# A change to a kernel

A Trainium2 kernel in raw Bass. Each change is traced through the code before it is run; then its result is given, and at the end why.

## The inputs

From the reference program:

~~~python
D_MODEL = 1024
BATCH = 1
SEQ = 256
DEPTH = 1
NSA_HEADS = 8
NSA_KV_GROUPS = 2
NSA_HPG = NSA_HEADS // NSA_KV_GROUPS
NSA_HEAD_DIM = 64
CMP_BLOCK = 32
CMP_STRIDE = 16
CMP_HIDDEN = 256
SLC_BLOCK = 64
SLC_TOPK = 16
WINDOW = 512
Q_BLOCK = 128
GDN_HEADS = 4
GDN_HEAD_DIM = 128
GDN_CONV = 4
GDN_CHUNK = 64
N_EXPERTS = 32
TOP_K = 4
D_EXPERT = 1024
SWIGLU_LIMIT = 7.0
SWIGLU_ALPHA = 1.702
MOE_ROW_BLOCK = 256
EPS = 1e-6
NEG = -1e30
NSA_WIDTH = NSA_HEADS * NSA_HEAD_DIM
NSA_KV_WIDTH = NSA_KV_GROUPS * NSA_HEAD_DIM
GDN_WIDTH = GDN_HEADS * GDN_HEAD_DIM
MIX_WIDTH = NSA_WIDTH + GDN_WIDTH
IN_SPLITS = (NSA_WIDTH, NSA_KV_WIDTH, NSA_KV_WIDTH, NSA_KV_WIDTH, NSA_KV_WIDTH, NSA_KV_WIDTH,
             NSA_KV_WIDTH, 3 * NSA_HEADS, 3 * GDN_WIDTH, GDN_WIDTH, GDN_HEADS, GDN_HEADS)
IN_WIDTH = sum(IN_SPLITS)
kernel_name = 'hybrid_nsa_gdn_moe_block'
~~~

The reference program's inputs, by name, type and shape:

~~~text
x: float32 [1, 256, 1024]
attn_norm_g: float32 [1, 1024]
w_in: float32 [1, 1024, 3360]
nsa_q_norm_g: float32 [1, 64]
nsa_kc_norm_g: float32 [1, 64]
nsa_ks_norm_g: float32 [1, 64]
nsa_kw_norm_g: float32 [1, 64]
cmp_k_pos: float32 [1, 32, 64]
cmp_k_w1: float32 [1, 2048, 256]
cmp_k_b1: float32 [1, 256]
cmp_k_w2: float32 [1, 256, 64]
cmp_k_b2: float32 [1, 64]
cmp_v_pos: float32 [1, 32, 64]
cmp_v_w1: float32 [1, 2048, 256]
cmp_v_b1: float32 [1, 256]
cmp_v_w2: float32 [1, 256, 64]
cmp_v_b2: float32 [1, 64]
nsa_out_norm_g: float32 [1, 512]
gdn_conv_w: float32 [1, 4, 1536]
gdn_a_log: float32 [1, 4]
gdn_dt_bias: float32 [1, 4]
gdn_out_norm_g: float32 [1, 128]
w_out: float32 [1, 1024, 1024]
ffn_norm_g: float32 [1, 1024]
router_w: float32 [1, 1024, 32]
router_b: float32 [1, 32]
exp_w_gate: float32 [1, 32, 1024, 1024]
exp_b_gate: float32 [1, 32, 1024]
exp_w_up: float32 [1, 32, 1024, 1024]
exp_b_up: float32 [1, 32, 1024]
exp_w_down: float32 [1, 32, 1024, 1024]
exp_b_down: float32 [1, 32, 1024]
~~~

## The kernel

This version passes the check below. Parts that the changes do not touch are left out, as marked.

~~~python
from contextlib import ExitStack
import concourse.bass as bass
from concourse import mybir
F32 = mybir.dt.float32
I32 = mybir.dt.int32
ACT = mybir.ActivationFunctionType
ALU = mybir.AluOpType
AX = mybir.AxisListType
P = 128
SEQ = 256
D = 1024
T2 = SEQ // P
# ... lines 13 to 17 left out
NE = 32
# ... lines 19 to 21 left out
SLOTS = 10
PAIRS = NE // 2
BODY = 5
LAPS = 6
SINGLY = 24
TURNS = (PAIRS - 1) // BODY
CHUNKS = 12
# ... lines 29 to 31 left out
C_ID = 0
# ... lines 33 to 61 left out
LAST_USER = {("qkv", 1): "q0", ("qkv", 3): "q1", ("qkv", 5): "q2", ("uc", 1): "c", ("ub", 1): "b", ("ua", 1): "a",
# ... lines 63 to 69 left out
assert len(EXPERT_RING) == SLOTS and CHUNKS * BODY == SLOTS * LAPS and 1 + BODY * TURNS == PAIRS
def slab_plan():
    uses, landed, plan = [0] * SLOTS, [0] * SLOTS, {}
    for i, name in enumerate(SLABS):
        s = i % FRONT_SLOTS
        landed[s] += 16 * PIECES.get(name, 1)
        plan[name] = (s, landed[s], uses[s])
        uses[s] += 1
    for name, s in REGIONS.items():
        plan[name] = (s, 0, 0)
        uses[s] += 1
    return plan, uses, landed
# ... lines 82 to 84 left out
def pe_front_order():
# ... lines 86 to 88 left out
    for i, (t, b, g) in enumerate(attn_steps()):
        if i == 3:
            j += [("nat", 0, 1), ("nat", 1, 1), ("qT", 1), ("kT", 1)]
        elif i == 5:
            j += [("xT", 0, 1), ("xT", 1, 1), ("kk", 0), ("kk", 1), ("nat", 0, 0), ("nat", 1, 0)]
        elif i == 6:
            j += [("cmpT",)]
        elif i == 7:
# ... lines 97 to 119 left out
def bank_plan():
    used, plan, turn = [0] * 8, {}, 0
    for job in pe_front_order():
        if job[0] == "OT":
            b = 6 + job[1]
        elif job in BANKS:
# ... lines 126 to 129 left out
        plan[job] = (b, used[b])
        used[b] += 1
    return plan
def hybrid_block(nc, a, out):
    slab, front_uses, front_landed = slab_plan()
    bank = bank_plan()
# ... lines 136 to 141 left out
    with ctx:
# ... lines 143 to 145 left out
        def sem(name):
            if name not in sems:
                sems[name] = ctx.enter_context(nc.semaphore(name))
            return sems[name]
# ... lines 150 to 180 left out
        ident = marks[:, C_ID:C_ID + P]
# ... lines 182 to 269 left out
        m_hT = [nsa[:, 512:1024], nsa[:, 1024:1536]]
        m_g = nsa[:, 1536:2048]
        m_sg = nsa[:, 2048:2560]
        m_gs = m_g
        m_uc = nsa[:, 2560:3072]
        m_act = m_sg
        m_aT = nsa[:, 3072:3584]
        m_y = nsa[:, 3584:4608]
# ... lines 278 to 282 left out
        ps = [ctx.enter_context(nc.psum_tensor(f"bank{b}", [P, 512], F32)) for b in range(8)]
        bG, bU, bA, bT1, bT2, bD, bS0, bS1 = ps
        scatter_bank = ((bS0, bT2), (bS1, bT1))
# ... lines 286 to 289 left out
        def ringv(s):
            return late[s] if s in late else ring[:, PLACE[s] * 4096:(PLACE[s] + 1) * 4096]
        def pairv(s):
            return nsa[:, 6144:] if s in late else ring[:, PLACE[s] * 4096:(PLACE[s] + 2) * 4096]
        def signal_of(job):
            if job in LAST_USER:
                s, _, uses = slab[LAST_USER[job]]
                return freed[s], uses + 1
# ... lines 298 to 307 left out
        def chunk(r, turn, j):
            k = j % SLOTS
            s = EXPERT_RING[k]
            lap = r * ((6 * NE + SLOTS - 1 - k) // SLOTS) + turn * LAPS + j // SLOTS
            return s, lap + front_uses[s], lap * 16 + (front_landed[s] + 16)
        def second_half(j):
            k = j % SLOTS
            s = EXPERT_RING[k]
            n = j // SLOTS + 1 if j < SINGLY else len([i for i in range(SINGLY) if i % SLOTS == k]) + 1
            return front_landed[s] + 16 * n
# ... lines 318 to 323 stand in the diff
            return ap.rearrange("p a b -> p (a b)")
        w_in = a["w_in"][0]
        wi = w_in.rearrange("(c p) n -> p c n", p=P)
        w_out = a["w_out"][0]
        wexp = [a[n][0].rearrange("e (p h c) f -> e h p (c f)", h=2, p=P)
                for n in ("exp_w_gate", "exp_w_up", "exp_w_down")]
        whole = [a[n][0].rearrange("e (p r) f -> e p (r f)", p=P) for n in ("exp_w_gate", "exp_w_up", "exp_w_down")]
        def rows_of_runs(v):
            return v.rearrange("p (q h c) -> p h c q", h=2, c=4)
        def place_of_runs(v):
# ... lines 334 to 336 left out
        def _(sp):
            cols = {"q0": 1304, "q1": 1816, "q2": 2328, "b": 512, "a": 0, "z": 2840}
            def load(name):
                s, _, uses = slab[name]
                if uses > 0:
                    sp.wait_ge(freed[s], uses)
                dst = ringv(s)
                v = dst.rearrange("p (c n) -> p c n", c=KC)
                if name in cols:
                    sp.dma_start(v, wi[:, :, cols[name]:cols[name] + 512]).then_inc(landed[s], 16)
                elif name == "c":
                    sp.dma_start(v[:, :, 0:280], wi[:, :, 1024:1304]).then_inc(landed[s], 16)
                    sp.dma_start(v[:, :, 280:288], wi[:, :, 3352:3360]).then_inc(landed[s], 16)
                elif name in ("w1k", "w1v"):
                    src = a["cmp_k_w1" if name == "w1k" else "cmp_v_w1"][0]
                    sp.dma_start(dst.rearrange("p (j n) -> p j n", j=16),
                                 src.rearrange("(j p) n -> p j n", p=P)).then_inc(landed[s], 16)
                elif name == "wo_gdn":
                    sp.dma_start(dst.rearrange("p (k n) -> p k n", k=4),
                                 w_out[512:1024, :].rearrange("(k p) n -> p k n", p=P)).then_inc(landed[s], 16)
                else:
                    v = w_out[0:512, :].rearrange("(g k d) n -> g d k n", g=2, k=4)
                    for g in range(2):
                        sp.dma_start(dst[64 * g:64 * g + 64, :].rearrange("p (k n) -> p k n", k=4),
                                     v[g]).then_inc(landed[s], 16)
            def row(lo, n, name, signal, part=(0, P), table=bc):
                sp.dma_start(table[part[0]:part[0] + part[1], lo:lo + n],
                             a[name][0].partition_broadcast(part[1])).then_inc(sem(signal), 16)
            xi = a["x"][0].rearrange("(t p) d -> t p d", p=P)
            sp.dma_start(xt[:, 0, :], xi[0]).then_inc(sem("x0_landed"), 16)
            sp.dma_start(gv[0:KC, :], a["attn_norm_g"][0].rearrange("(c p) -> c p", p=P)).then_inc(sem("gain_landed"), 16)
            sp.dma_start(marks[:, :], a["const_table"][:, 0:C_ONE]).then_inc(sem("ident_landed"), 16)
            sp.dma_start(xt[:, 1, :], xi[1]).then_inc(sem("x1_landed"), 16)
# ... lines 370 to 373 left out
            sp.dma_start(cst[:, C_ONE:], a["const_table"][:, C_ONE:]).then_inc(sem("const_landed"), 16)
            sp.dma_start(vec[V_CONV:V_CONV + 48, :],
                         a["gdn_conv_w"][0].rearrange("j (m p) -> (j m) p", p=P)).then_inc(sem("vec_landed"), 16)
            sp.dma_start(vec[V_OUTG:V_OUTG + 4, :].rearrange("k (g d) -> k g d", g=2),
                         a["nsa_out_norm_g"][0].rearrange("(g k d) -> k g d", g=2, k=4)).then_inc(sem("vec_landed"), 16)
            for v, nm in enumerate(("cmp_k_pos", "cmp_v_pos")):
                sp.dma_start(vec[V_POS + 16 * v:V_POS + 16 * v + 16, :].rearrange("j (i d) -> j i d", i=2),
                             a[nm][0].rearrange("(j i) d -> j i d", i=2)).then_inc(sem("vec_landed"), 16)
            sp.dma_start(vec[V_FG:V_FG + 8, :],
# ... lines 383 to 396 left out
            for v, nm in enumerate(("cmp_k_w2", "cmp_v_w2")):
                sp.dma_start(w2[:, 2 * v * DH:2 * (v + 1) * DH].rearrange("p (j n) -> p j n", j=2),
                             a[nm][0].rearrange("(j p) n -> p j n", p=P)).then_inc(sem("w2_landed"), 16)
            sp.dma_start(rw[:, :].rearrange("p (c n) -> p c n", c=KC),
                         a["router_w"][0].rearrange("(c p) n -> p c n", p=P)).then_inc(sem("rw_landed"), 16)
            sp.dma_start(g2, a["ffn_norm_g"][0].rearrange("(p h c) -> p h c", h=2, c=4)).then_inc(sem("gain2_landed"), 16)
            for i, nm in enumerate(("exp_b_down", "exp_b_gate", "exp_b_up")):
                sp.dma_start(btab[NE * i:NE * (i + 1), :], a[nm][0]).then_inc(sem("btab_landed"), 16)
            for name in SLABS[5:]:
                load(name)
            def halves(r, turn, lo, hi):
                for j in range(lo, hi):
                    s, uses, _ = chunk(r, turn, j)
                    sp.wait_ge(freed[s], uses)
                    sp.dma_start(ringv(s), wexp[j % 6 // 2][turn * (2 * BODY) + j // 6, j % 2]).then_inc(landed[s], 16)
            def chunks(r, turn, lo, hi):
                for j in range(lo, hi, 2):
                    s, uses, _ = chunk(r, turn, j + 1)
# ... lines 415 to 433 stand in the diff
                    sp.wait_ge(sem("added"), 4 * (PAIRS - 1) + 2 * hf + t + 1)
                    sp.dma_start(oo[t][:, 512 * hf:512 * hf + 512], xt[:, t, 512 * hf:512 * hf + 512])\
                        .then_inc(sem("out_written"), 16)
            sp.wait_ge(sem("counts_ready"), 1)
            most = sp.value_load(cnt_i[0:1, 0:1], min_val=0, max_val=SEQ)
            with sp.Fori(1, ROUNDS) as r:
                with sp.If(most > r * CAP):
                    chunks(r, 0, 0, CHUNKS)
                    with sp.Fori(0, TURNS) as turn:
                        chunks(r, turn, CHUNKS, CHUNKS * (BODY + 1))
                    sp.wait_ge(sem("added"), (r + 1) * (4 * PAIRS))
                    sp.wait_ge(sem("out_written"), (r + 3) * 16)
                    sp.dma_start(out[0].rearrange("(t p) d -> p t d", p=P), xt).then_inc(sem("out_written"), 16)
            sp.wait_ge(sem("out_written"), 4 * 16)
        @block.tensor
        def _(pe):
# ... lines 450 to 460 left out
            for _ in range(8):
# ... lines 462 to 465 left out
            done(pe.transpose(o[:, 0:KC], gv[0:KC, :], ident[0:KC, 0:KC]), ("gT",))
            def turn_x(t):
                for i in range(2):
                    pe.wait_ge(sem("h1_ready" if i else "h0_ready"), t + 1)
                    o = take(("hT", t, i))
                    for c in range(4):
                        m = pe.transpose(o[:, c * P:(c + 1) * P], h[:, t, (4 * i + c) * P:(4 * i + c + 1) * P], ident)
                    done(m, ("hT", t, i))
            def natural(job, t, name, n, between=None):
                s, val, _ = slab[name]
                w = ringv(s).rearrange("p (c n) -> p c n", c=KC)
# ... lines 477 to 485 left out
            def qkv(i):
                s, val, _ = slab[f"q{i // 2}"]
                w = ringv(s).rearrange("p (c n) -> p c n", c=KC)
# ... lines 489 to 496 left out
            def turn4(job, cols):
                o = take(job)
                for hd in range(4):
                    m = pe.transpose(o[:, hd * P:(hd + 1) * P], cols(hd), ident)
                done(m, job)
            def heads(job, lhs, rhs):
                o = take(job)
                for hd in range(4):
                    n = len(lhs)
                    for i in range(n):
                        m = pe.matmul(o[:, hd * P:(hd + 1) * P], lhs[i][:, hd, :], rhs[i][:, hd, :],
# ... lines 508 to 516 left out
            done(pe.transpose(o[:, 0:V_END], vec[0:V_END, :], ident[0:V_END, 0:V_END]), ("vecT",))
# ... lines 518 to 532 left out
            def turn_nsa(t):
# ... lines 534 to 536 left out
                for b in range(2):
                    m = pe.transpose(o[:, b * P:(b + 1) * P], two_heads(nrm[:, t, 8 + 2 * b:10 + 2 * b, :]), ident)
# ... lines 539 to 557 left out
            def values(p):
                t, b, _ = steps[2 * p]
# ... lines 560 to 566 left out
            def cmp_hidden():
                pe.wait_ge(sem("cx_ready"), 1)
                (sk, vk, _), (sv, vv, _) = slab["w1k"], slab["w1v"]
# ... lines 570 to 572 left out
                for j in range(8):
                    for hf in range(2):
                        for v, s in ((0, sk), (1, sv)):
                            row = 64 * v + 32 * hf
                            m = pe.matmul(o[row:row + 32, 0:256], two_heads(cx[:, v, 8 * hf + j]),
                                          ringv(s).rearrange("p (j n) -> p j n", j=16)[:, 8 * hf + j, :],
# ... lines 579 to 583 left out
            for i, (t, b, g) in enumerate(steps):
# ... lines 585 to 587 left out
                elif i == 5:
# ... lines 589 to 591 left out
                elif i == 6:
                    o = take(("cmpT",))
                    for v in range(2):
                        for tt in range(T2):
                            m = pe.transpose(o[:, v * SEQ + tt * P:v * SEQ + (tt + 1) * P],
                                             ub[:, tt, v * P:(v + 1) * P], ident)
                    done(m, ("cmpT",))
                elif i == 7:
# ... lines 600 to 632 left out
            def cmp_hidden_turned():
                pe.wait_ge(sem("hid_ready"), 1)
                o = take(("hidT",))
                for j in range(2):
                    m = pe.transpose(o[:, j * P:(j + 1) * P], hid[:, j * P:(j + 1) * P], ident)
# ... lines 638 to 647 left out
            def cmp_keys_turned():
                pe.wait_ge(sem("kcn_ready"), 1)
                o = take(("kcT",))
                done(pe.transpose(o[0:64, 0:64], kcn[0:64, :], ident[0:64, 0:64]), ("kcT",))
# ... lines 652 to 658 left out
            def cmp_weights(t):
                pe.wait_ge(sem("pc_ready"), t + 1)
                o = take(("pcT", t))
                for k in range(4):
                    m = pe.transpose(o[0:64, k * P:(k + 1) * P], two_heads(pc[:, k, :, :]), ident)
# ... lines 664 to 669 left out
            for lv in range(1, LEVELS):
# ... lines 671 to 676 left out
                elif lv == 3:
                    cmp_output()
                elif lv == 4:
                    cmp_keys_turned()
                elif lv == 6:
# ... lines 682 to 692 left out
                elif lv == 4:
# ... lines 694 to 702 left out
            def project(name, t, n):
                lo, sl = {"yg": (4, "wo_gdn"), "yn": (0, "wo_nsa")}[name]
                s, val, _ = slab[sl]
                w = ringv(s).rearrange("p (k n) -> p k n", k=4)
# ... lines 707 to 722 left out
            def router(t, half):
                pe.wait_ge(sem("rw_ready"), 1)
                copied(pe, ("x2T", t, half))
                o = ps[bank["lgT", t][0]] if half else take(("lgT", t))
                for g in range(4):
                    c = 4 * half + g
                    m = pe.matmul(o[32 * g:32 * g + 32, 0:P], rw[:, c * NE:(c + 1) * NE], x2T[:, c, t * P:(t + 1) * P],
                                  start=(half == 0), stop=(half == 1), skip_group_check=True)
                if half:
# ... lines 732 to 737 left out
            def keep_busy(n):
                for _ in range(n):
                    pe.matmul(bS1[:, 0:256], ident, xt[:, 0, 0:256], start=True, stop=True, skip_group_check=True)
# ... lines 741 to 786 left out
            def in_runs(w, fh):
                return w.rearrange("p (q h c) -> p h q c", h=2, c=4)[:, fh]
            def biases(buf):
                for fh in range(2):
                    for w, o in enumerate((bG, bU)):
                        rows = slice(NE * (w + 1), NE * (w + 2))
                        pe.matmul(o[64 * fh:64 * fh + 64, :], m_eb[buf][rows, :], in_runs(btab[rows, :], fh),
# ... lines 794 to 811 left out
            def gather(buf, m, first=False):
                pe.wait_ge(sem("sel_ready"), m + 1)
                if not first:
                    pe.wait_ge(sem("hg_read"), m)
                for t in range(T2):
                    for hf in range(2):
                        i = pe.matmul(bA[64 * hf:64 * hf + 64, :], m_sel[buf][:, t, :], h2[:, t, 512 * hf:512 * hf + 512],
                                      start=(t == 0), stop=(t == 1), skip_group_check=True)
                i.then_inc(sem("gathered"), 1)
            def turn_rows(m, first=False):
                pe.wait_ge(sem("hg_read"), m + 1)
                if not first:
                    pe.wait_ge(sem("eT_read"), m)
# ... lines 825 to 834 stand in the diff
                        pe.wait_ge(landed[s], second_half(j))
# ... lines 836 to 842 stand in the diff
                            wc = w[:, c, 512 * fh:512 * fh + 512] if o is bD else in_runs(w[:, c, :], fh)
                            i = pe.matmul(o[64 * fh:64 * fh + 64, :], lt, wc,
                                          start=(opens and cc == 0), stop=(cc == 7), skip_group_check=True)
                            if fh == 1 and c == 3:
                                i.then_inc(freed[s], 1)
                return i
            def pair(r, turn, i, head=False, opens=False, last=False):
                it = r * PAIRS + turn * BODY + i
# ... lines 851 to 864 stand in the diff
                            i = pe.transpose(bS0[:, t * P:(t + 1) * P], m_selw[:, t, :], ident)
# ... lines 866 to 880 stand in the diff
                        i = pe.matmul(scatter_bank[hf][t][:, :], m_selwT[:, t, :], m_y[:, 512 * hf:512 * hf + 512],
                                      start=True, stop=not opens)
                        if opens:
                            i = pe.matmul(scatter_bank[hf][t][:, :], m_gT[0:NE, t, :], btab[0:NE, 512 * hf:512 * hf + 512],
                                          start=False, stop=True)
                        i.then_inc(sem("scattered"), 1)
            gather(0, 0, first=True)
            keep_busy(2)
            turn_rows(0, first=True)
            keep_busy(2)
            banks_out(4, 5, 6)
            pair(0, 0, 0, head=True)
            with pe.Fori(0, TURNS - 1) as turn:
                for i in range(1, BODY + 1):
                    pair(0, turn, i)
            for i in range(1, BODY + 1):
                pair(0, TURNS - 1, i, opens=(i == 1), last=(i == BODY))
            pe.wait_ge(sem("counts_ready"), 1)
# ... lines 899 to 906 stand in the diff
                            pair(r, turn, i)
        @block.scalar
        def _(act):
            nchain = [0]
            def link(ins):
                nchain[0] += 1
                ins.then_inc(sem("act_chain"), 1)
                act.wait_ge(sem("act_chain"), nchain[0])
            def act_(o, i, f, **k):
                return nc.scalar.activation(o, i, f, **k)
            def copy(o, i):
                return nc.scalar.activation(o, i, ACT.Copy)
# ... lines 919 to 921 left out
            def evac(job, dst, src):
                for d_, s_ in zip(dst, src):
                    ins = copy(d_, s_)
# ... lines 925 to 958 left out
            read(copy(vT[:, :], o[:, 0:V_END]), ("vecT",))
# ... lines 960 to 1002 left out
            for i, (t, b, g) in enumerate(steps):
# ... lines 1004 to 1006 left out
                elif i == 5:
                    ev_qk(1)
                    ev_nat(0)
                elif i == 6:
# ... lines 1011 to 1015 left out
                elif i == 7:
# ... lines 1017 to 1030 left out
                elif i == 4:
                    silu(0)
                elif i == 6:
# ... lines 1034 to 1043 left out
                elif i == 5:
# ... lines 1045 to 1048 left out
            def ev_OT(t):
                o = full(act, ("OT", t))
                copy(oraw[:, t], o[:, :].rearrange("p (h n) -> p h n", h=4))
                read(act_(osq[:, t], o[:, :].rearrange("p (h n) -> p h n", h=4), ACT.Square), ("OT", t))
            for lv in range(1, LEVELS):
# ... lines 1054 to 1060 left out
                elif lv == 2:
# ... lines 1062 to 1065 left out
                elif lv == 3:
                    root(ssk[0:64, :], "ssk_ready", "sqk_ready")
                elif lv == 4:
# ... lines 1069 to 1071 left out
                elif lv == 5:
# ... lines 1073 to 1075 left out
                elif lv == 6:
# ... lines 1077 to 1094 left out
            def kept(t, i):
                q = slice(64 * i, 64 * i + 64)
                copy(place_of_runs(h2[:, t, :])[:, :, :, q], rows_of_runs(xt[:, t, :])[:, :, :, q]).then_inc(sem("h2_ready"), 1)
# ... lines 1098 to 1106 left out
            read(copy(lgT[:, 0, :], full(act, ("lgT", 0))[:, 0:P]), ("lgT", 0))
            copy(place_of_runs(h2[:, 0, :]), rows_of_runs(xt[:, 0, :])).then_inc(sem("h2_ready"), 1)
            kept(1, 0)
            copied(act, ("yg", 1, 1))
            act_(nsa[:, 1536:2048], xt[:, 1, 512:1024], ACT.Square, accum_out=ssx2[:, 1:2]).then_inc(sem("ssx2_ready"), 1)
            x2_out(1, 1)
            root(ssx2[:, 1:2], "msx2_ready", "rms2_ready", 2)
            kept(1, 1)
            act.wait_ge(sem("lgm_ready"), 1)
            act_(lg, lg, ACT.Exp).then_inc(sem("lge_ready"), 1)
            def rows_out(m, first=False):
                act.wait_ge(sem("gathered"), m + 1)
# ... lines 1119 to 1139 stand in the diff
            pair(0, 0, 0)
            with act.Fori(0, TURNS - 1) as turn:
# ... lines 1142 to 1153 stand in the diff
                            pair(r, turn, i)
        @block.gpsimd
        def _(pool):
            nchain = [0]
            def link(ins):
                nchain[0] += 1
                ins.then_inc(sem("pool_chain"), 1)
                pool.wait_ge(sem("pool_chain"), nchain[0])
            G = nc.gpsimd
            told = {}
            def link_as(ins, name):
                told[name] = told.get(name, 0) + 1
# ... lines 1166 to 1176 left out
            link(G.tensor_tensor(fold, marks[:, C_ID:C_ID + NE], marks[:, C_ID + NE:C_ID + 2 * NE], ALU.add))
            link(G.tensor_tensor(fold, fold, marks[:, C_ID + 2 * NE:C_ID + 3 * NE], ALU.add))
            link_as(G.tensor_tensor(fold, fold, marks[:, C_ID + 3 * NE:C_ID + 4 * NE], ALU.add), "fold_ready")
# ... lines 1180 to 1184 left out
            for lv in range(1, LEVELS):
                mask = bcast(cst[:, C_LV + (lv - 1) * P:C_LV + lv * P].unsqueeze(1), [P, 4, P])
                for t in range(T2):
                    if lv == 1:
                        copied(pool, ("kk", t))
                    elif lv == 2:
# ... lines 1191 to 1194 left out
                if lv == 1:
# ... lines 1196 to 1201 left out
                    for v in range(2):
                        for g in range(2):
                            pairs = cz[:, v, g, :].rearrange("p (c j i) -> p j c i", j=8, i=2)[:, :, :, 0]
                            for u in range(2):
                                rows = vT[:, V_POS + 16 * v + 8 * u:V_POS + 16 * v + 8 * u + 8].unsqueeze(2)
                                ins = G.tensor_tensor(cx[:, v, 8 * u:8 * u + 8, g, 0:NCMP],
                                                      pairs[:, :, u:u + NCMP], bcast(rows, [P, 8, NCMP]), ALU.add)
# ... lines 1209 to 1215 left out
                elif lv == 3:
# ... lines 1217 to 1226 left out
        def _(dve):
# ... lines 1228 to 1234 left out
            def link_as(ins, name):
                told[name] = told.get(name, 0) + 1
# ... lines 1237 to 1241 left out
            def rstd(ap, n, wait, sqrt, name=None):
                link_as(V.tensor_scalar(ap, ap, 1.0 / n, EPS, ALU.mult, ALU.add), wait)
# ... lines 1244 to 1259 left out
            def conv(i):
                copied(dve, ("qkv", i))
                for tap in range(4):
                    for u in range(2):
# ... lines 1264 to 1268 left out
                        else:
                            ins = V.scalar_tensor_tensor(out=cv[:, m, :], in0=src, scalar=w, in1=cv[:, m, :],
                                                         op0=ALU.mult, op1=ALU.add)
# ... lines 1272 to 1278 left out
            link(V.tensor_tensor(gdt, uc[:, :, 152:156], bcast(bc[:, B_DT:B_DT + 4].unsqueeze(1), [P, T2, 4]), ALU.add))
# ... lines 1280 to 1284 left out
            link_as(V.tensor_scalar(sc32, sc32, 1.0, None, ALU.add), "sc1_ready")
            dve.wait_ge(sem("ln_ready"), 1)
            link(V.tensor_tensor(gg, gg, gdt, ALU.add))
# ... lines 1288 to 1296 left out
            for t in range(T2):
# ... lines 1298 to 1303 left out
                link_read(V.tensor_tensor(dec4[:, t], ov, bcast(cst[:, C_DM:C_DM + P].unsqueeze(1), [P, 4, P]), ALU.add), ("gb", t))
# ... lines 1305 to 1309 left out
            def nsa_norm(t):
# ... lines 1311 to 1313 left out
                link(V.tensor_reduce(ssn[:, t, :], sq, AX.X, ALU.add))
# ... lines 1315 to 1322 left out
            def l2_squares(k):
# ... lines 1324 to 1328 left out
                link(V.tensor_reduce(s_, sq, AX.X, ALU.add))
                c = 1.0 if k else float(HD)
                link_as(V.tensor_scalar(s_, s_, c, c * EPS, ALU.mult, ALU.add), "ssq_ready")
# ... lines 1332 to 1342 left out
            def step_scores(i):
# ... lines 1344 to 1350 left out
                for k in range(2):
                    o = full(dve, ("s", t, b, g, k))
                    link_read(V.scalar_tensor_tensor(out=p_[:, 2 * k:2 * k + 2, 0:n],
                                                     in0=o[:, 0:2 * n].rearrange("p (q s) -> p q s", q=2),
                                                     scalar=DH ** -0.5, in1=bcast(mask.unsqueeze(1), [P, 2, n]),
                                                     op0=ALU.mult, op1=ALU.add), ("s", t, b, g, k))
# ... lines 1357 to 1368 left out
            for i in range(len(steps)):
# ... lines 1370 to 1373 left out
                elif i == 7:
# ... lines 1375 to 1382 left out
                elif i == 4:
                    l2_scale(1)
                elif i == 5:
                    l2_squares(0)
                elif i == 6:
                    l2_scale(0)
                    for t in range(T2):
                        m0 = vnew[:, t]
                        link(V.tensor_tensor(m0, bst4[:, t], bcast(cst[:, C_M0:C_M0 + P].unsqueeze(1), [P, 4, P]), ALU.mult))
                        link_as(V.tensor_tensor(invU[t], bcast(ident.unsqueeze(1), [P, 4, P]), m0, ALU.subtract), "U_ready")
                step_weights(i)
            def cmp_scores(t):
                ov = full(dve, ("sc", t))[:, 0:128].rearrange("p (h c) -> p h c", h=8)
                link_read(V.scalar_tensor_tensor(out=smc[t], in0=ov, scalar=DH ** -0.5,
                                                 in1=bcast(cst[:, C_CA + 16 * t:C_CA + 16 * t + 16].unsqueeze(1), [P, 8, 16]),
                                                 op0=ALU.mult, op1=ALU.add), ("sc", t))
                link(V.tensor_reduce(mc, smc[t], AX.X, ALU.max))
                link_as(V.tensor_tensor(smc[t], smc[t], bcast(mc.unsqueeze(2), [P, 8, 16]), ALU.subtract), "smc_ready")
            def cmp_weights(t):
# ... lines 1402 to 1404 left out
                link(V.tensor_reduce(dc, smc[t], AX.X, ALU.add))
# ... lines 1406 to 1414 left out
            for lv in range(1, LEVELS):
                if lv == 1:
                    dve.wait_ge(sem("late_rows"), 16 * LATE_ROWS)
                    o = full(dve, ("hid",))
                    for v in range(2):
                        r0 = 64 * v
                        link(V.tensor_tensor(hid[r0:r0 + 32, :], o[r0:r0 + 32, 0:256], bcc[r0:r0 + 32, B_B1:B_B1 + 256],
                                             ALU.add))
                    for v in range(2):
                        r0 = 64 * v
                        ins = V.tensor_tensor(hid[r0:r0 + 32, :], hid[r0:r0 + 32, :], o[r0 + 32:r0 + 64, 0:256], ALU.add)
                    link_read(ins, ("hid",))
                elif lv == 5:
                    cmp_scores(0)
                    cmp_scores(1)
                elif lv == 6:
# ... lines 1431 to 1440 left out
                elif lv == 3:
                    o = full(dve, ("cmp2",))
                    link_read(V.tensor_tensor(kv2[0:64, :], o[0:64, 0:128], bcc[0:64, B_B2:B_B2 + 128], ALU.add), ("cmp2",))
                    link(V.tensor_tensor(kcn[0:64, :], kv2[0:64, 0:64], kv2[0:64, 0:64], ALU.mult))
                    link(V.tensor_reduce(ssk[0:64, :], kcn[0:64, :], AX.X, ALU.add))
# ... lines 1446 to 1458 left out
            def gdn_squares(t):
                copied(dve, ("o", t))
                link(V.tensor_tensor(osc[:, t], og[:, t], og[:, t], ALU.mult))
                link(V.tensor_reduce(sso[:, t, :], osc[:, t], AX.X, ALU.add))
# ... lines 1463 to 1467 left out
            def add_nsa(t, n):
                o = full(dve, ("yn", t, n))
                xs = xt[:, t, n * 512:(n + 1) * 512]
                link_read(V.scalar_tensor_tensor(out=xs, in0=o[:, :], scalar=rsn[:, t:t + 1], in1=xs,
                                                 op0=ALU.mult, op1=ALU.add), ("yn", t, n))
            def add_gdn(t, n):
                o = full(dve, ("yg", t, n))
                xs = xt[:, t, n * 512:(n + 1) * 512]
                link_read(V.tensor_tensor(xs, xs, o[:, :], ALU.add), ("yg", t, n))
            def second_rstd(t):
                dve.wait_ge(sem("ssx2_ready"), 2 * t + 1)
                if t == 0:
                    link_as(V.tensor_scalar(ssx2[:, 0:1], ssx2[:, 0:1], 1.0 / D, EPS, ALU.mult, ALU.add), "msx2_ready")
                else:
                    link_as(V.scalar_tensor_tensor(out=ssx2[:, 1:2], in0=ssx2[:, 1:2], scalar=1.0 / D, in1=ssx2h,
                                                   op0=ALU.mult, op1=ALU.add), "msx2_ready")
                dve.wait_ge(sem("rms2_ready"), t + 1)
                link(V.reciprocal(ssx2[:, t:t + 1], ssx2[:, t:t + 1]))
            def first_half_square():
                dve.wait_ge(sem("ssx2_ready"), 2)
                link(V.tensor_scalar(ssx2h, ssx2h, 1.0 / D, EPS, ALU.mult, ALU.add))
            def logits(t):
                o = full(dve, ("lg", t))
                link_read(V.scalar_tensor_tensor(out=lg[:, t, :], in0=o[:, 0:NE], scalar=ssx2[:, t:t + 1],
                                                 in1=bc[:, B_RB:B_RB + NE], op0=ALU.mult, op1=ALU.add), ("lg", t))
# ... lines 1493 to 1515 left out
            def one_hot(buf, e):
                V.tensor_tensor(m_eb[buf], bcast(marks[:, bass.ds(e + (C_ID + NE), 1)], [P, CAP]),
                                bcast(marks[:, bass.ds(e + (C_ID + 2 * NE), 1)], [P, CAP]), ALU.add)\
                    .then_inc(sem("eb_ready"), 1)
            one_hot(0, 0)
# ... lines 1521 to 1531 left out
            link(V.scalar_tensor_tensor(out=posm[:, :, 0:NE], in0=o[:, 0:64].rearrange("p (t n) -> p t n", t=T2),
                                        scalar=1.0, in1=chosen, op0=ALU.add, op1=ALU.mult))
            iota = marks[:, C_IO:C_IO + CAP]
            def select(buf, e):
                for t in range(T2):
                    ins = V.tensor_scalar(m_sel[buf][:, t, :], iota, posm[:, t, bass.ds(e, 1)], ssx2[:, t:t + 1],
                                          ALU.is_equal, ALU.mult)
                ins.then_inc(sem("sel_ready"), 1)
            def turned_out(buf, m):
                dve.wait_ge(sem("rows_turned"), m + 1)
                V.tensor_tensor(m_hT[buf].rearrange("p (c h n) -> p c h n", c=4, h=2),
# ... lines 1543 to 1549 stand in the diff
                    n = it * 2 + par
                    if par == 0:
                        for t in range(T2):
                            for u in range(2):
                                ins = V.tensor_scalar(m_selw[:, t, u * CAP:(u + 1) * CAP], iota,
                                                      posm[:, t, bass.ds(e0 + u, 1)],
                                                      gates[:, t, bass.ds(e0 + u, 1)], ALU.is_equal, ALU.mult)
# ... lines 1557 to 1575 stand in the diff
                    dve.wait_ge(sem("added"), it * 4)
                for hf in range(2):
                    for t in range(T2):
                        dve.wait_ge(sem("scattered"), it * 4 + (2 * hf + t + 1))
                        xs = xt[:, t, 512 * hf:512 * hf + 512]
                        V.tensor_tensor(xs, xs, scatter_bank[hf][t][:, :], ALU.add).then_inc(sem("added"), 1)
            select(0, 0)
            dve.wait_ge(sem("gain2_landed"), 16)
            link_read(V.tensor_reduce(cmax, full(dve, ("pos",))[:, 64:96], AX.X, ALU.max), ("pos",))
            link_as(V.tensor_copy(cnt_i[:, :], cmax), "counts_ready")
            dve.wait_ge(sem("lge_ready"), 1)
            link(V.tensor_tensor(lg, lg, chosen, ALU.mult))
            link(V.tensor_reduce(gsum, lg, AX.X, ALU.add))
            link(V.reciprocal(gsum, gsum))
# ... lines 1590 to 1608 stand in the diff
                            pair(r, turn, i)
                    dve.wait_ge(sem("out_written"), (r + 4) * 16)
                    V.tensor_scalar(cmax, cmax, 1.0, None, ALU.mult)
LATE_ROWS = 7
_INS = ['x', 'attn_norm_g', 'w_in', 'nsa_q_norm_g', 'nsa_kc_norm_g', 'nsa_ks_norm_g', 'nsa_kw_norm_g',
        'cmp_k_pos', 'cmp_k_w1', 'cmp_k_b1', 'cmp_k_w2', 'cmp_k_b2', 'cmp_v_pos', 'cmp_v_w1', 'cmp_v_b1',
        'cmp_v_w2', 'cmp_v_b2', 'nsa_out_norm_g', 'gdn_conv_w', 'gdn_a_log', 'gdn_dt_bias', 'gdn_out_norm_g',
        'w_out', 'ffn_norm_g', 'router_w', 'router_b', 'exp_w_gate', 'exp_b_gate', 'exp_w_up', 'exp_b_up',
        'exp_w_down', 'exp_b_down']
def const_table():
    import numpy as np
# ... lines 1620 to 1653 left out
~~~

## The check

Each version is built for the chip and then run in the instruction-level simulator with its race detector on. The run must end, and the outputs must be finite and agree with the reference within bounds. A version can fail by a data race, a semaphore race, a deadlock, NaN or inf, wrong values, a read of memory that it has not written, or a refusal by the build. The simulator fills memory that was never written with NaN and refuses most reads of bytes that still belong to an earlier tile.

## Change 1, to the kernel above

~~~diff
--- before.py
+++ after.py
@@ -318,6 +318,8 @@
         def used(eng, r, turn, j):
             s, uses, _ = chunk(r, turn, j)
             eng.wait_ge(freed[s], uses + 1)
+        def left_out(r):
+            return 0 if isinstance(r, int) else 1
         def bcast(ap, shape):
             return ap.to_broadcast(shape)
         def two_heads(ap):
@@ -415,19 +417,21 @@
                     sp.wait_ge(freed[s], uses)
                     s = chunk(r, turn, j)[0]
                     sp.dma_start(pairv(s), whole[j % 6 // 2][turn * (2 * BODY) + j // 6]).then_inc(landed[s], 16)
-            def last_chunk():
-                s, uses, _ = chunk(0, TURNS - 1, CHUNKS * (BODY + 1) - 1)
+            def last_half(w, name, back):
+                s, uses, _ = chunk(0, TURNS - 1, CHUNKS * (BODY + 1) - back)
                 sp.wait_ge(freed[s], uses)
                 for c in range(4):
-                    sp.dma_start(ringv(s)[:, 1024 * c:1024 * c + 1024], wexp[2][NE - 1, 1][:, 1024 * c:1024 * c + 1024])\
-                        .then_inc(sem(f"piece_landed{c}"), 16)
+                    sp.dma_start(ringv(s)[:, 1024 * c:1024 * c + 1024], wexp[w][NE - 1, 1][:, 1024 * c:1024 * c + 1024])\
+                        .then_inc(sem(f"{name}_piece_landed{c}"), 16)
             halves(0, 0, 0, SINGLY)
             chunks(0, 0, SINGLY, CHUNKS * (BODY + 1))
             for turn in range(1, TURNS - 1):
                 chunks(0, turn, CHUNKS, CHUNKS * (BODY + 1))
             chunks(0, TURNS - 1, CHUNKS, CHUNKS * (BODY + 1) - 6)
-            halves(0, TURNS - 1, CHUNKS * (BODY + 1) - 6, CHUNKS * (BODY + 1) - 1)
-            last_chunk()
+            halves(0, TURNS - 1, CHUNKS * (BODY + 1) - 6, CHUNKS * (BODY + 1) - 3)
+            last_half(1, "up", 3)
+            halves(0, TURNS - 1, CHUNKS * (BODY + 1) - 2, CHUNKS * (BODY + 1) - 1)
+            last_half(2, "down", 1)
             oo = out[0].rearrange("(t p) d -> t p d", p=P)
             for hf in range(2):
                 for t in range(T2):
@@ -825,10 +829,10 @@
                 for j in range(4):
                     i = pe.transpose(bT1[:, j * P:(j + 1) * P], m_hg[:, j * P:(j + 1) * P], ident)
                 i.then_inc(sem("rows_turned"), 1)
-            def stream(o, r, turn, j0, lhs, opens=False, pieces=False):
+            def stream(o, r, turn, j0, lhs, opens=False, pieces=False, blocks=None):
                 for j in (j0, j0 + 1):
                     s, _, val = chunk(r, turn, j)
-                    apart = pieces and j == CHUNKS * (BODY + 1) - 1
+                    apart = pieces and {CHUNKS * (BODY + 1) - 3: "up", CHUNKS * (BODY + 1) - 1: "down"}.get(j)
                     if j == j0:
                         pe.wait_ge(landed[s], val)
                     elif j < SINGLY or pieces and not apart:
@@ -836,7 +840,9 @@
                     w = ringv(s).rearrange("p (c f) -> p c f", c=4)
                     for c in range(4):
                         if apart:
-                            pe.wait_ge(sem(f"piece_landed{c}"), 16)
+                            pe.wait_ge(sem(f"{apart}_piece_landed{c}"), 16)
+                        if blocks and j == j0 and c % 2 == 0:
+                            pe.wait_ge(sem("aT_read"), blocks + c // 2)
                         cc = (j - j0) * 4 + c
                         lt = lhs[:, (cc % 4) * P + (cc // 4) * CAP:(cc % 4) * P + (cc // 4) * CAP + CAP]
                         for fh in range(2):
@@ -851,14 +857,16 @@
                 j0 = CHUNKS * i
                 for par in range(2):
                     n = it * 2 + par
-                    m = n + r
+                    m = n + r - left_out(r)
+                    final = last and par == 1
                     if not (head and par == 0):
                         pe.wait_ge(sem("eb_ready"), m + 1)
                         biases(par)
                     pe.wait_ge(sem("eT_read"), m + 1)
                     for w, o in enumerate((bG, bU)):
-                        stream(o, r, turn, j0 + 6 * par + 2 * w, m_hT[par], pieces=(last and par == 1))
-                    gather(1 - par, m + 1)
+                        stream(o, r, turn, j0 + 6 * par + 2 * w, m_hT[par], pieces=final)
+                    if not final:
+                        gather(1 - par, m + 1)
                     if par == 0:
                         pe.wait_ge(sem("selw_ready"), it + 1)
                         for t in range(T2):
@@ -866,15 +874,22 @@
                             if opens:
                                 i = pe.transpose(bS0[0:NE, (2 + t) * P:(3 + t) * P], gates[:, t, 0:NE], ident)
                         i.then_inc(sem("selw_turned"), 1)
-                    pe.wait_ge(sem("act_ready"), n + 1)
-                    for j in range(4):
-                        i = pe.transpose(bT2[:, j * P:(j + 1) * P], m_act[:, j * P:(j + 1) * P], ident)
-                    i.then_inc(sem("act_turned"), 1)
-                    turn_rows(m + 1)
-                    pe.wait_ge(sem("aT_read"), n + 1)
-                    stream(bD, r, turn, j0 + 6 * par + 4, m_aT, opens=True, pieces=(last and par == 1))
+                    if final:
+                        for k in range(2):
+                            pe.wait_ge(sem("act_ready"), n + 1 + k)
+                            for j in (2 * k, 2 * k + 1):
+                                i = pe.transpose(bT2[:, j * P:(j + 1) * P], m_act[:, j * P:(j + 1) * P], ident)
+                            i.then_inc(sem("act_turned"), 1)
+                    else:
+                        pe.wait_ge(sem("act_ready"), n + 1 + left_out(r))
+                        for j in range(4):
+                            i = pe.transpose(bT2[:, j * P:(j + 1) * P], m_act[:, j * P:(j + 1) * P], ident)
+                        i.then_inc(sem("act_turned"), 1)
+                        turn_rows(m + 1)
+                        pe.wait_ge(sem("aT_read"), n + 1 + left_out(r))
+                    stream(bD, r, turn, j0 + 6 * par + 4, m_aT, opens=True, pieces=final, blocks=(n + 1 if final else None))
                 pe.wait_ge(sem("selwT_read"), it + 1)
-                pe.wait_ge(sem("eT_read"), it * 2 + (r + 3))
+                pe.wait_ge(sem("eT_read"), it * 2 + (r + (2 if last else 3 - left_out(r))))
                 for hf, y_ready in enumerate(("y0_read", "y1_read")):
                     pe.wait_ge(sem(y_ready), it * 2 + 2)
                     for t in range(T2):
@@ -899,8 +914,8 @@
             most = pe.value_load(cnt_i[0:1, 0:1], min_val=0, max_val=SEQ)
             with pe.Fori(1, ROUNDS) as r:
                 with pe.If(most > r * CAP):
-                    gather(0, r * (NE + 1))
-                    turn_rows(r * (NE + 1))
+                    gather(0, r * (NE + 1) - 1)
+                    turn_rows(r * (NE + 1) - 1)
                     pair(r, 0, 0)
                     with pe.Fori(0, TURNS) as turn:
                         for i in range(1, BODY + 1):
@@ -1119,21 +1134,27 @@
                 if not first:
                     act.wait_ge(sem("rows_turned"), m)
                 copy(m_hg, bA[:, :]).then_inc(sem("hg_read"), 1)
-            def pair(r, turn, i, opens=False):
+            def pair(r, turn, i, opens=False, last=False):
                 it = r * PAIRS + turn * BODY + i
                 for par in range(2):
                     n = it * 2 + par
-                    m = n + r
+                    m = n + r - left_out(r)
                     act.wait_ge(sem("gate_read"), n + 1)
                     act_(m_sg, m_g, ACT.Sigmoid, scale=1.702).then_inc(sem("sg_ready"), 1)
-                    rows_out(m + 1)
+                    if not (last and par == 1):
+                        rows_out(m + 1)
                     if par == 0:
                         act.wait_ge(sem("selw_turned"), it + 1)
                         if opens:
                             copy(m_gT, bS0[0:NE, 256:512].rearrange("p (t n) -> p t n", t=T2))
                         copy(m_selwT, bS0[:, 0:256].rearrange("p (t n) -> p t n", t=T2)).then_inc(sem("selwT_read"), 1)
-                    act.wait_ge(sem("act_turned"), n + 1)
-                    copy(m_aT, bT2[:, :]).then_inc(sem("aT_read"), 1)
+                    if last and par == 1:
+                        for k in range(2):
+                            act.wait_ge(sem("act_turned"), n + 1 + k)
+                            copy(m_aT[:, 256 * k:256 * k + 256], bT2[:, 256 * k:256 * k + 256]).then_inc(sem("aT_read"), 1)
+                    else:
+                        act.wait_ge(sem("act_turned"), n + 1 + left_out(r))
+                        copy(m_aT, bT2[:, :]).then_inc(sem("aT_read"), 1)
                     used(act, r, turn, CHUNKS * i + 6 * par + 5)
                     copy(m_y[64 * par:64 * par + 64, 0:512], bD[0:64, :]).then_inc(sem("y0_read"), 1)
             rows_out(0, first=True)
@@ -1142,12 +1163,12 @@
                 for i in range(1, BODY + 1):
                     pair(0, turn, i)
             for i in range(1, BODY + 1):
-                pair(0, TURNS - 1, i, opens=(i == 1))
+                pair(0, TURNS - 1, i, opens=(i == 1), last=(i == BODY))
             act.wait_ge(sem("counts_ready"), 1)
             most = act.value_load(cnt_i[0:1, 0:1], min_val=0, max_val=SEQ)
             with act.Fori(1, ROUNDS) as r:
                 with act.If(most > r * CAP):
-                    rows_out(r * (NE + 1))
+                    rows_out(r * (NE + 1) - 1)
                     pair(r, 0, 0)
                     with act.Fori(0, TURNS) as turn:
                         for i in range(1, BODY + 1):
@@ -1543,7 +1564,7 @@
                                 bT1[:, :].rearrange("p (c h n) -> p c h n", c=4, h=2),
                                 bcast(g2.rearrange("p h c -> p c h").unsqueeze(3), [P, 4, 2, CAP]), ALU.mult)\
                     .then_inc(sem("eT_read"), 1)
-            def pair(r, turn, i, head=False):
+            def pair(r, turn, i, head=False, last=False):
                 it = r * PAIRS + turn * BODY + i
                 e0 = turn * (2 * BODY) + 2 * i
                 for par in range(2):
@@ -1557,19 +1578,28 @@
                         ins.then_inc(sem("selw_ready"), 1)
                     used(dve, r, turn, CHUNKS * i + 6 * par + 1)
                     V.tensor_scalar(m_g, bG[:, :], 7.0, None, ALU.min).then_inc(sem("gate_read"), 1)
-                    select(1 - par, e0 + (par + 1))
-                    one_hot(1 - par, e0 + (par + 1))
+                    final = last and par == 1
+                    if not final:
+                        select(1 - par, e0 + (par + 1))
+                        one_hot(1 - par, e0 + (par + 1))
                     dve.wait_ge(sem("sg_ready"), n + 1)
                     V.tensor_tensor(m_gs, m_g, m_sg, ALU.mult).then_inc(sem("gs_done"), 1)
                     used(dve, r, turn, CHUNKS * i + 6 * par + 3)
-                    V.tensor_scalar(m_uc, bU[:, :], -7.0, 7.0, ALU.max, ALU.min).then_inc(sem("up_read"), 1)
-                    dve.wait_ge(sem("gs_done"), n + 1)
-                    dve.wait_ge(sem("up_read"), n + 1)
-                    V.scalar_tensor_tensor(out=m_act.rearrange("p (c q) -> p q c", c=4),
-                                           in0=m_uc.rearrange("p (q c) -> p q c", c=4), scalar=1.0,
-                                           in1=m_gs.rearrange("p (q c) -> p q c", c=4), op0=ALU.add, op1=ALU.mult)\
-                        .then_inc(sem("act_ready"), 1)
-                    turned_out(1 - par, it * 2 + par + (r + 1))
+                    for k in range(2 if final else 1):
+                        cs = slice(2 * k, 2 * k + 2) if final else slice(0, 4)
+                        done_ = n + 1 + k + left_out(r)
+                        V.tensor_scalar(m_uc.rearrange("p (q c) -> p q c", c=4)[:, :, cs],
+                                        bU[:, :].rearrange("p (q c) -> p q c", c=4)[:, :, cs], -7.0, 7.0, ALU.max, ALU.min)\
+                            .then_inc(sem("up_read"), 1)
+                        dve.wait_ge(sem("gs_done"), n + 1)
+                        dve.wait_ge(sem("up_read"), done_)
+                        V.scalar_tensor_tensor(out=m_act.rearrange("p (c q) -> p q c", c=4)[:, :, cs],
+                                               in0=m_uc.rearrange("p (q c) -> p q c", c=4)[:, :, cs], scalar=1.0,
+                                               in1=m_gs.rearrange("p (q c) -> p q c", c=4)[:, :, cs],
+                                               op0=ALU.add, op1=ALU.mult)\
+                            .then_inc(sem("act_ready"), 1)
+                    if not final:
+                        turned_out(1 - par, it * 2 + par + (r + 1 - left_out(r)))
                     used(dve, r, turn, CHUNKS * i + 6 * par + 5)
                     V.tensor_copy(m_y[64 * par:64 * par + 64, 512:1024], bD[64:128, :]).then_inc(sem("y1_read"), 1)
                 if not head:
@@ -1590,19 +1620,21 @@
             link(V.tensor_tensor(gates[:, :, 0:NE], lg, bcast(gsum.unsqueeze(2), [P, T2, NE]), ALU.mult))
             turned_out(0, 0)
             pair(0, 0, 0, head=True)
-            with dve.Fori(0, TURNS) as turn:
+            with dve.Fori(0, TURNS - 1) as turn:
                 for i in range(1, BODY + 1):
                     pair(0, turn, i)
+            for i in range(1, BODY + 1):
+                pair(0, TURNS - 1, i, last=(i == BODY))
             most = dve.value_load(cnt_i[0:1, 0:1], min_val=0, max_val=SEQ)
             with dve.Fori(1, ROUNDS) as r:
                 with dve.If(most > r * CAP):
                     dve.wait_ge(sem("out_written"), (r + 3) * 16)
-                    dve.wait_ge(sem("gathered"), r * (NE + 1))
+                    dve.wait_ge(sem("gathered"), r * (NE + 1) - 1)
                     V.tensor_scalar(posm, posm, float(-CAP), None, ALU.add).then_inc(sem("shifted"), 1)
                     dve.wait_ge(sem("shifted"), r)
                     select(0, 0)
                     one_hot(0, 0)
-                    turned_out(0, r * (NE + 1))
+                    turned_out(0, r * (NE + 1) - 1)
                     pair(r, 0, 0)
                     with dve.Fori(0, TURNS) as turn:
                         for i in range(1, BODY + 1):
~~~

### Trace

1. Hunks in order.
 - `left_out(r)`: 0 for a Python int, 1 for a loop value.
 - SP: `last_half` replaces `last_chunk`. Chunks 69 (up) and 71 (down) go in four pieces each, on `up_piece_landed{c}` and `down_piece_landed{c}`.
 - PE `stream`: `apart` becomes a name, and `blocks` adds waits on `aT_read`.
 - PE `pair`: `m` shifts. The final expert (n = 31) drops `gather` and `turn_rows`, and transposes `m_act` into `bT2` in two halves.
 - PE rounds: start index `r*(NE+1) - 1`.
 - ACT: `last`. The final expert drops `rows_out` and copies `bT2` to `m_aT` in two halves.
 - DVE: the final expert drops `select`, `one_hot` and `turned_out`. `m_uc` and `m_act` are made in halves, and the last turn is unrolled.

2. SP loads. CHUNKS*(BODY+1) = 72.
 - `last_half(1, "up", 3)` is j = 69: 69 % 6 // 2 = 1 (up), 69 % 2 = 1, expert 20 + 11 = 31. This matches `wexp[1][NE - 1, 1]`.
 - `last_half(2, "down", 1)` is j = 71: 71 % 6 // 2 = 2, also expert 31.
 - `halves` covers 66, 67, 68, then 70. Together 66 to 71 are loaded once each, in order.
 - Each wait `freed[s] >= uses` comes from `chunk`, as before.

3. Could the missing +16 on `landed` for j = 69 starve a later wait? Its slot index is k = 9, odd. Later rounds load with `pairv` and increment only the even chunk's `landed`. The odd slot is waited on only for `j < SINGLY` or `pieces`. For j = 9 and 19 `second_half` gives front + 16 and front + 32, already reached in round 0. Nothing starves.

4. PE reading the pieces. `apart` is "up" at 69, "down" at 71, and None at 67. There `pieces and not apart` still waits on `second_half(67)`: i in {7, 17}, so 3 landings, and the slot with index k = 7 gets its third from `halves`. At 69, each c waits for its own piece at 16. The piece covers columns 1024c to 1024c+1023, and `w[:, c, :]` is that span.

5. Gather-side counts.
 - `sel_ready`: `select(0, 0)` plus n = 0..30 gives 32. `gathered`, `hg_read`, `rows_turned` and `eT_read` also end at 32.
 - PE at n = 31 waits `eT_read >= 32` and `eb_ready >= 32`; both are reached.
 - After the last pair: `it*2 + (r + 2)` = 32. A middle pair, it = 7: 14 + 3 = 17, and turned_out calls so far are 1 + 16 = 17.
 - Round 1 starts at 33 - 1 = 32. `gather(0, 32)` wants `sel_ready` 33, the select after the shift, and `hg_read` 32. `turned_out(0, 32)` wants `rows_turned` 33. Pair 16 has n = 32 and m = 32 + 1 - 1 = 32. The end of pair 16 wants 32 + 1 + 2 = 35 = 32 + 1 + 2.
 - Round 1 adds 33, so round 2 starts at 65 = 66 - 1.
 No deadlock here.

6. Activation-side counts. `act_ready`, `act_turned`, `aT_read` and `up_read` each end round 0 at 31 + 2 = 33. Round 1, n = 32: PE wants `n + 1 + 1` = 34, the next increment. DVE's `done_` at n = 32 is 34. At n = 31 it is 32, then 33. `gs_done`, `sg_ready` and `gate_read` stay at n + 1, unsplit.

7. Removed waits. Without the last `gather`, could round 1 overwrite `bT1` under a DVE add? `scatter_bank[1][1]` is `bT1`. Round 1's `turn_rows(32)` needs `hg_read` 33, hence gather 32, hence `sel_ready` 33, which DVE issues after its adds. Closed by that chain. For the final scatter into `bT1`, the previous reader is `turned_out` for m = 31, closed by `eT_read >= 32`. DVE's `gathered >= 32` in round 1 covers every earlier read of `m_sel`.

8. Halved layouts. `m_act` as "p (c q) -> p q c" with c in 0..1 is columns 0..255, exactly what the transposes j = 0, 1 read. `m_uc` and `m_gs` use interleaved c, disjoint between halves. `m_act` aliases `m_sg`, already consumed when `gs_done` reaches 32. `m_gs` aliases `m_g`, not `m_act`, so k = 1 still finds it intact. The RAW on `m_uc` is closed by `up_read >= done_`.

9. `blocks` = 32. At c = 0 PE waits `aT_read >= 32`, at c = 2 for 33. For cc = 0, 1, `lt` lies in columns 0..255; for cc = 2, 3 in 256..511. The operands are ready. `bD` is free: ACT's `y0_read` copy for n = 30 precedes the `aT_read` increment on its FIFO queue, and DVE's `y1_read` copy precedes `act_ready` 32.

10. `bT2` in the final expert. PE runs, for k = 0 and 1, `pe.wait_ge(sem("act_ready"), n + 1 + k)`, two transposes, and `i.then_inc(sem("act_turned"), 1)`. ACT runs `act.wait_ge(sem("act_turned"), n + 1 + k)` and then `copy(m_aT[:, 256 * k:256 * k + 256], bT2[:, 256 * k:256 * k + 256])`.
 - After `act_turned` = 32, ACT may read `bT2` columns 0..255 on all 128 partitions.
 - PE meanwhile waits only for `act_ready` = 33, then writes `bT2` columns 256..511 on the same partitions.
 Does anything make PE wait for ACT's first copy? `act_ready` 33 comes from DVE, whose k = 1 body waits on `gs_done` and `up_read`, both its own. The first wait on `aT_read` is in `stream(bD, ...)`, after both transpose groups. Nothing orders the pair.

11. The bytes are disjoint but the bank is one: `bT2` is a 512-column fp32 tensor, 2 KiB. The Trainium skill's PSUM page says that a TensorE write and a ScalarE read in the same bank and quadrant at once collide, disjoint columns included, and that guarding must be by bank and quadrant. The old code transposed all four blocks before one increment, so this pair was ordered.

12. Would the two meet in time? DVE needs a 256-element PSUM read, about (120 + 256)/0.96 = 390 ns, then an SBUF op, about 330 ns, before `act_ready` 33. PE needs two fp32 transposes, and then ACT's copy takes about (172 + 256)/1.2 = 357 ns. These spans are close, so the overlap is possible but not certain. A detector going by order rather than time would see it on every schedule.

13. Other same-bank pairs. ACT reads `bD[0:64]` and DVE `bD[64:128]`, different quadrants. DVE's split reads of `bU` follow `used(... + 3)`, and PE does not write `bU` again in that expert. The final scatter into `bT2` follows the wait for `aT_read` 33.

14. Weighing: counts, pieces, layouts and buffer reuse all close. What stays open is the second transpose pair into `bT2` against ACT's first half copy, a PSUM bank conflict in round 0 that every run reaches. The doubt is whether a conflict over disjoint columns is reported when simulated times may narrowly miss. The forecast is a data race.

Verdict before the run: it fails with a data race (chance of passing: 32 in 100).

### Result

The version failed with a data race.

~~~text
PsumBankConflict: PSUM bank conflict (core 0): PE WRITE(bank4) and the earlier Activation READ(bank4) both use PSUM bank 4, partitions 0-31, and nothing orders them: the earlier instruction is Activation instruction #327 and engine PE is only synchronized with Activation instructions through #326.
Prior Instruction I-5357 : ACT Activation wait:S[act_turned]>=32 out=[dt.float32@nsa_set+3072:[[14336, 128], [1, 256]]] in=[dt.float32@bank4_set:[[512, 128], [1, 256]], 0, 1, 0] func=ActivationFunctionType.Copy  update:S[aT_read]++1
Current Instruction I-3459 :  PE Matmult wait:S[act_ready]>=33 out=[dt.float32@bank4_set+256:[[512, 128], [1, 128]]] in=[dt.float32@marks_set:[[192, 128], [1, 128]], dt.float32@nsa_set+2304:[[14336, 128], [1, 128]]] start_tensor_calc=True stop_tensor_calc=True is_transpose=True tile_size=(128, 128) tile_position=(0, 0) 
~~~

## Trying a fix

Step 10 found this fault. In the message, `bank4` is `bT2`: PE's transpose, released by `act_ready` >= 33, writes columns 256 onward, while Activation's copy, released by `act_turned` >= 32, reads columns 0 to 255, and PE is synchronized with Activation only through #326.

~~~diff
--- before.py
+++ after.py
@@ -876,8 +876,8 @@
                         i.then_inc(sem("selw_turned"), 1)
                     if final:
-                        for k in range(2):
+                        for k, tb in enumerate((bT2, bT1)):
                             pe.wait_ge(sem("act_ready"), n + 1 + k)
                             for j in (2 * k, 2 * k + 1):
-                                i = pe.transpose(bT2[:, j * P:(j + 1) * P], m_act[:, j * P:(j + 1) * P], ident)
+                                i = pe.transpose(tb[:, j * P:(j + 1) * P], m_act[:, j * P:(j + 1) * P], ident)
                             i.then_inc(sem("act_turned"), 1)
                     else:
@@ -1150,7 +1150,7 @@
                         copy(m_selwT, bS0[:, 0:256].rearrange("p (t n) -> p t n", t=T2)).then_inc(sem("selwT_read"), 1)
                     if last and par == 1:
-                        for k in range(2):
+                        for k, tb in enumerate((bT2, bT1)):
                             act.wait_ge(sem("act_turned"), n + 1 + k)
-                            copy(m_aT[:, 256 * k:256 * k + 256], bT2[:, 256 * k:256 * k + 256]).then_inc(sem("aT_read"), 1)
+                            copy(m_aT[:, 256 * k:256 * k + 256], tb[:, 256 * k:256 * k + 256]).then_inc(sem("aT_read"), 1)
                     else:
                         act.wait_ge(sem("act_turned"), n + 1 + left_out(r))
~~~

The second half moves to `bT1`, so the two halves stay independent without sharing a bank. `bT1` is free: the final expert drops `turn_rows`, and PE has waited for `eT_read` >= 32, after DVE's last `turned_out`. The scatter into `bT1` follows PE's wait for `aT_read` >= 33. No count changes. The remaining risk is a later fault that the first one hid, for example in the scatter or round 1; the traced counts make that unlikely. Chance of passing: 88 in 100.

The patched version passed the check.

The run confirms that moving the second block to `bT1` in both the transposes and the copies passes the check; the patched version was not run on a chip. The patch cures the fault and adds no wait, so PE's second group may still overlap ACT's first copy, and change 1 stays whole. A PE wait for `aT_read` >= n + 1 before the second group would also order them, at the cost of that overlap.

## Why change 1 failed

The deciding rule is on the PSUM page of the Trainium skill: different engines are kept apart by bank and quadrant, reads included, and disjoint columns do not help. Before change 1, all four transposes preceded the one `act_turned` increment that released the ACT copy.

A chip would be harmed whenever the two accesses overlap: that page reports that a TensorE write against a ScalarE read raises `PSUM_COLLISION` even at disjoint columns, mostly with wrong data read. How often they would overlap here was not measured.

The trace in hindsight. The forecast was right, and steps 10 and 11 decided it. The counts in steps 5 and 6 and the chunk numbers in step 2 hold when recomputed. Step 12's spans are estimates from cost formulas, and the verdict does not rest on them. The result settles the doubt in step 14 about disjoint columns and near-miss timing: the message objects because "nothing orders them", not because of a simulated overlap. The patched version's pass agrees with step 14 that this bank conflict was what stayed open.

To carry over. When a PSUM handoff between two engines is split into column blocks with an increment per block, check that the writer's next block either waits for the reader's previous copy or goes to another bank or quadrant. Disjoint columns of one bank and quadrant do not separate them.
